# A change to a kernel

A Trainium2 kernel in raw Bass. Each change is traced through the code before it is run; then its result is given, and at the end why.

## The inputs

From the reference program:

~~~python
D_MODEL = 1024
BATCH = 1
SEQ = 512
DEPTH = 2
DEC_BATCH = 8
DEC_SEQ = 8
PAST_LEN = 1024
PAGE_SIZE = 128
N_META = 16
N_A = DEPTH // 2
N_B = DEPTH - N_A
RET_HEADS = 4
RET_DK = D_MODEL // RET_HEADS
RET_DV = 2 * D_MODEL // RET_HEADS
RET_IN_WIDTH = 2 * RET_HEADS * RET_DK + 2 * RET_HEADS * RET_DV
RET_CHUNK = 128
ROPE_BASE = 10000.0
FOX_HEADS = 16
FOX_DH = D_MODEL // FOX_HEADS
FOX_SCALE = FOX_DH ** -0.5
Q_BLOCK = 128
D_FF = 4 * D_MODEL
EPS = 1e-6
MASK_VALUE = -1e30
kernel_name = 'yoco_retention_fox_decoder'
_drawn_inputs = setup_inputs
def setup_inputs(seed: int = 0) -> dict:
    key = jax.random.key(seed)
    ks = jax.random.split(key, 24)
    f32 = jnp.float32
    n_pages = PAST_LEN // PAGE_SIZE
    n_used = DEC_BATCH * n_pages
    n_pool = n_used + n_used // 4
    def nrm(k, shape, scale=1.0):
        return jax.random.normal(k, shape, f32) * scale
    return {
        'x_prompt': nrm(ks[0], (BATCH, SEQ, D_MODEL)),
        'x_sample': nrm(ks[1], (DEC_BATCH, DEC_SEQ, D_MODEL)),
        'state_ret': nrm(ks[2], (N_A, DEC_BATCH, RET_HEADS, RET_DK, RET_DV), 0.5),
        'cache_k': nrm(ks[3], (n_pool, PAGE_SIZE, FOX_HEADS, FOX_DH)),
        'cache_v': nrm(ks[4], (n_pool, PAGE_SIZE, FOX_HEADS, FOX_DH)),
        'cache_logf': jax.nn.log_sigmoid(4.0 + nrm(ks[5], (n_pool, PAGE_SIZE, FOX_HEADS))),
        'page_table': jax.random.permutation(ks[6], n_pool)[:n_used].reshape(DEC_BATCH, n_pages).astype(jnp.int32),
        'meta': nrm(ks[7], (N_META, D_MODEL)),
        'g_attn': 1.0 + 0.02 * nrm(ks[8], (DEPTH, D_MODEL)),
        'g_mlp': 1.0 + 0.02 * nrm(ks[9], (DEPTH, D_MODEL)),
        'w_ret_in': nrm(ks[10], (N_A, D_MODEL, RET_IN_WIDTH), D_MODEL ** -0.5),
        'w_ret_out': nrm(ks[11], (N_A, RET_HEADS * RET_DV, D_MODEL), (RET_HEADS * RET_DV) ** -0.5),
        'g_kv': 1.0 + 0.02 * nrm(ks[12], (D_MODEL,)),
        'w_kvf': nrm(ks[13], (D_MODEL, 2 * D_MODEL + FOX_HEADS), D_MODEL ** -0.5),
        'b_f': jax.random.uniform(ks[14], (FOX_HEADS,), f32, 2.0, 6.0),
        'g_k': 1.0 + 0.02 * nrm(ks[15], (FOX_DH,)),
        'w_fox_qg': nrm(ks[16], (N_B, D_MODEL, 2 * D_MODEL), D_MODEL ** -0.5),
        'g_q': 1.0 + 0.02 * nrm(ks[17], (N_B, FOX_DH)),
        'w_fox_out': nrm(ks[18], (N_B, D_MODEL, D_MODEL), D_MODEL ** -0.5),
        'w_mlp_up': nrm(ks[19], (DEPTH, D_MODEL, D_FF), D_MODEL ** -0.5),
        'w_mlp_down': nrm(ks[20], (DEPTH, D_FF, D_MODEL), D_FF ** -0.5),
    }
def setup_inputs(seed=0):
    import zlib
    import numpy as np
    out = dict(_drawn_inputs(seed))
    spreads = {}
    factors = {'cache_logf': 7.772, 'g_kv': 2.862, 'g_k': 3.017, 'g_q': 8.0}
    for name, (base, spread) in spreads.items():
        noise = np.random.default_rng([zlib.crc32(name.encode()), seed]).standard_normal(out[name].shape)
        drawn = base * np.exp(spread * noise) if base else spread * noise
        out[name] = __import__('jax').numpy.asarray(drawn.astype(out[name].dtype))
    for name, factor in factors.items():
        out[name] = (out[name] * factor).astype(out[name].dtype)
    return out
~~~

## The kernel

This version passes the check below. Parts that the changes do not touch are left out, as marked.

~~~python
from contextlib import ExitStack
import numpy as np
import concourse.bass as bass
from concourse import mybir
F32 = mybir.dt.float32
F32R = mybir.dt.float32r
I32 = mybir.dt.int32
ALU = mybir.AluOpType
ACT = mybir.ActivationFunctionType
AX = mybir.AxisListType.X
P = 128
D = 1024
KT = D // P
NSAMP, NMETA, NPROMPT = 64, 16, 512
T = NSAMP + NMETA + NPROMPT
HF = T // 2
SW = T // 4
L0 = NMETA
HL2 = (T - L0) // 2
SL2 = (T - L0) // 4
W0 = NSAMP + NMETA
DB, DS = 8, 8
RH, DK, DV = 4, 256, 512
FH, DH = 16, 64
# ... lines 25 to 30 left out
BW = 256
# ... lines 32 to 36 left out
    at, out = 0, {}
# ... lines 38 to 68 left out
    diff = i[None, :] - i[:, None]
# ... lines 70 to 114 left out
class Blk:
    def __init__(self, c, half=0):
        self.c, self.half = c, half
    def __add__(self, j):
        return Blk(self.c + j, self.half)
    @property
    def n(self):
        return self.c + 2 * self.half
    @property
    def slot(self):
        return self.c % 2
    @property
    def uses(self):
        return self.c // 2 + 1 + self.half
class Tally:
    def __init__(self, sem):
        self.sem, self.base, self.k = sem, 0, 0
# ... lines 132 to 136 left out
        self.before, self.base, self.k = self.base + self.k, self.base + self.k + per * i, 0
# ... lines 138 to 140 left out
N_RET = 4
N_MLP0 = N_RET + 10 * (RH - 1) + 6
N_Q = N_MLP0 + 32
# ... lines 144 to 146 left out
N_V = N_K + 4
N_OUT = N_V + 4
N_MLP1 = N_OUT + 4
N_END = N_MLP1 + 32
def program(nc, io):
    ctx = ExitStack()
    with ctx:
        def sem(name):
            return ctx.enter_context(nc.semaphore(name))
        PS = ctx.enter_context(nc.psum_tensor("PS", [P, 8, 512], F32))
# ... lines 157 to 159 left out
        def place(name, shape, at, dt=F32):
            n = 4
            for s in shape[1:]:
                n *= s
            n = (n + 31) // 32 * 32
            assert at + n <= arena_bytes, (name, at, n)
            return nc.alloc_sbuf_tensor_at(name, shape, dt, offset=base + at), at + n
        X, at = place("X", [P, KT, T], 0)
        WR = []
        WH = []
        WL = []
        for s in range(2):
            t_, at = place(f"w_raw{s}", [P, KT * BW], at)
            WR.append(t_)
        W_AT = []
        for s in range(2):
            W_AT.append(at)
            t_, at = place(f"w_hi{s}", [P, KT * BW], at, F32R)
            WH.append(t_)
            t_, at = place(f"w_lo{s}", [P, KT * BW], at, F32R)
            WL.append(t_)
        CK, at = place("c_keep_sb", [P, KEEP_N], at)
        GN, at = place("gains", [P, 5, KT], at)
        GK, at = place("gain_k", [P, 2], at)
        BF, at = place("b_f_sb", [FH, 1], at)
        R0 = at
        XH, at = place("x_hi", [P, KT, T], R0, F32R)
        XL, at = place("x_lo", [P, KT, T], at, F32R)
        R1 = at
        TT, at = place("temps", [P, 2, T], R1)
        TT4 = TT[:].rearrange("p a (b n) -> p (a b) n", b=2)
        RR, at = place("rms", [P, T], at)
        RX, at = place("inv_root", [P, T], at)
        RC, at = place("inv_root_col", [P, 8], at)
        R2 = at
        CR, at = place("c_ret_sb", [P, RET_N], R2)
        Q, at = place("ret_q", [P, 2, T], at)
        K, at = place("ret_k", [P, 2, T], at)
        QD, at = place("ret_q_decayed", [P, 2, T], at)
        V, at = place("ret_v", [P, 5, DV], at)
        G, at = place("ret_gate", [P, 4, T], at)
        O, at = place("ret_o", [P, 4, T], at)
        S, at = place("ret_state", [P, 2, DV], at)
        KS, at = place("sample_k_parts", [96, DB, DK], at, F32R)
        KM, _ = place("meta_k_decayed", [W0, DK], R1)
        KD, at = place("k_decayed", [P, 4, DK], at)
        AT, at = place("scores_t", [P, 4, P], at)
        AT0, at = place("scores_t_w0", [W0, W0], at)
        Y0 = at
        YH, at = place("y_hi", [P, 4, T], Y0, F32R)
        YL, at = place("y_lo", [P, 4, T], at, F32R)
        SB = []
        at = Y0
        for s in range(4):
            t_, at = place(f"sample_state{s}", [P, 2, DV], at)
            SB.append(t_)
        VS, _ = place("sample_v_parts", [96, 2, DV], Y0 + 2 * 4 * 4 * T, F32R)
# ... lines 217 to 223 stand in the diff
        TQ, at = place("fox_q_tok", [P, 5, D], TQ0)
        TK0 = at
        TK, at = place("fox_k_tok", [P, 5, D], TK0)
        LF, at = place("logf", [FH, T], at)
        CU, at = place("cum_parts", [P, NKEY], at, F32R)
        CL, at = place("sample_cum", [P, SK], at)
        CF, at = place("c_fox_sb", [P, FOX_N], at)
        NSR, at = place("negsel_r", [P, FH], at, F32R)
        GKB, at = place("gain_k_row", [P, DH], at)
        NM, at = place("neg_max", [P, 4], at)
        SM, at = place("row_sum", [P, 4], at)
        RM, at = place("row_inv", [P, 4], at)
        LS, at = place("sample_logf", [P, NSAMP], at)
        LFO, a2 = place("logf_tok", [P, 5, FH], R1 + 4 * D)
        SS, a2 = place("sum_squares", [P, 5, FH], a2)
        assert a2 <= R1 + 8 * T
        PT1, at = place("page_table_row", [1, DB * NPAGE], at, I32)
        PT2, at = place("page_table_col", [DB * NPAGE, 1], at, I32)
        LFP, at = place("logf_pages", [DB * NPAGE, PAGE * FH], TK0)
        LFK, at = place("logf_keys", [P, NPAGE, DB, FH], at)
        KTT, _ = place("fox_k_t", [P, KT, T], R0 + 4 * KT * T)
        PTS, at = place("probs_t", [P, 2, 4 * P], R0)
        PP, at = place("probs", [P, 2 * NKEY], at)
        PTM, at = place("probs_t_meta", [2 * NMETA, P], at)
        PB, at = place("sample_probs", [P, SK], at)
        PSN, at = place("sample_probs_t_new", [NSAMP, P], at)
        OX, at = place("o_by_head", [P, 4, DH], at)
        OS, at = place("o_tok", [P, DH], at)
        KN, at = place("new_k_t", [P, 8, NSAMP], at)
        assert at <= R0 + 4 * KT * T
        VM, _ = place("meta_v_by_head", [2 * NMETA, KT, P], R1)
        KNS, _ = place("new_k_rows", [P, 512], R1 + 8 * T)
        KP, at = place("k_page_t", [P, NTURN, 8, P], TK0)
        PSM, at = place("sample_probs_t", [P, 8, P], at)
        W_RAW_AT = 4 * KT * T
        QB, _ = place("q_blocks", [P, 8, DB, 32], W_RAW_AT + 4 * KT * BW * (N_OUT % 2))
# ... lines 260 to 265 left out
        YO, _ = place("y_tokens", [P, 5, D], R0)
        FYH, at = place("fox_y_hi", [P, KT, T], R2 + 2 * 4 * KT * T + 4 * 4 * HF, F32R)
        FYL, at = place("fox_y_lo", [P, KT, T], at, F32R)
# ... lines 269 to 286 left out
        raw_in = [sem("raw_in0"), sem("raw_in1")]
        hi_done = sem("hi_done")
        lo_done = sem("lo_done")
        unit_ready = sem("unit_ready")
        evac_done = sem("evac_done")
# ... lines 292 to 295 left out
        root_done = sem("root_done")
# ... lines 297 to 325 left out
        yhi_done = sem("yhi_done")
        ylo_done = sem("ylo_done")
# ... lines 328 to 333 stand in the diff
        f_exp = sem("f_exp")
        f_ln = sem("f_ln")
# ... lines 336 to 407 left out
        def part(w, n):
            w = w[:].rearrange("p (t n) -> p t n", t=KT)
            return w[:, :, 0:FH] if isinstance(n.n, int) and n.n == N_F else w
        def by_row(src):
            n = src.shape[1] // 2
# ... lines 413 to 420 stand in the diff
        def live(j):
            return 0 <= j < NPAIR
# ... lines 423 to 429 left out
        def _(sp):
            def weights(n, src, kt=KT, cols=BW):
                sp.wait_ge(lo_done, n.n + 1)
                sp.dma_start(WR[n.slot][:, 0:kt * cols].rearrange("p (t n) -> p t n", t=kt), src) \
                    .then_inc(raw_in[n.slot], 16)
# ... lines 435 to 455 left out
            for i in range(2):
# ... lines 457 to 459 left out
                sp.dma_start(XT[NSAMP:W0, 0, c], io["meta"][:, c]).then_inc(x_tok_in[i], 16)
# ... lines 461 to 463 left out
            sp.dma_start(CR[:], io["c_ret"]).then_inc(const_in, 16)
# ... lines 465 to 476 left out
            def mlp(n0, l):
                with sp.Fori(0, 4) as c:
                    n = Blk(n0, 4 * c)
                    for j in range(4):
                        weights(n + j, w_up[l][:, :, bass.ds(D * c + BW * j, BW)])
                    for j in range(4):
# ... lines 483 to 489 stand in the diff
            with nc.allow_non_contiguous_dma(reason="the gain of the keys, on every partition"):
                sp.dma_start(GKB[:], io["g_k"].rearrange("(o d) -> o d", o=1).to_broadcast([P, DH])) \
                    .then_inc(fox_in, 16)
            for j in range(8):
                weights(Blk(N_Q + j), w_qg[:, :, BW * j:BW * j + BW])
            n = Blk(N_F)
            sp.wait_ge(lo_done, n.n + 1)
            sp.dma_start(WR[n.slot][:].rearrange("p (t n) -> p t n", t=KT)[:, :, 0:FH], w_kvf[:, :, 2 * D:2 * D + FH]) \
                .then_inc(raw_in[n.slot], 16)
            for j in range(8):
                weights(Blk(N_K + j), w_kvf[:, :, BW * j:BW * j + BW])
            sp.wait_ge(fox_in, 16 * 4)
# ... lines 502 to 513 left out
            def k_next(b, p):
                if b < DB:
                    sp.wait_ge(k_turned, NPAGE * b + p + 1)
# ... lines 517 to 528 left out
            for b in range(DB + 1):
                for p in range(4):
                    k_next(b, p)
                if b == DB:
                    sp.wait_ge(ss_ready, DB)
# ... lines 534 to 537 left out
            sp.wait_ge(v_used, NPAGE * DB)
# ... lines 539 to 542 left out
            for w in range(5):
                sp.wait_ge(yo_done, 2 * (w + 1))
                if w == 0:
                    y = io["y_sample"].rearrange("b s d -> (b s) d")
                    sp.dma_start(y[L0:NSAMP], YO[0:NSAMP - L0, 0, :]).then_inc(y_out, 16)
                    sp.dma_start(y[0:L0], YO[NSAMP - L0:NSAMP, 0, :]).then_inc(y_out, 16)
                else:
                    sp.dma_start(io["y_prompt"][0, P * (w - 1):P * w, :], YO[:, w, :]).then_inc(y_out, 16)
            sp.wait_ge(y_out, 16 * 6)
        @block.gpsimd
        def _(pool):
            pool.sem_inc(lo_done, 2)
            def split(n):
# ... lines 556 to 574 stand in the diff
            def bank(n, m, hf, late=False):
                return PS[:, 4 * n.slot + 2 * m + hf, 0:HL2 if late else HF]
            def begin(n):
                pe.wait_ge(lo_done, n.n + 3)
                pe.wait_ge(evac_done, n.n + 1)
            def unit(n, xh, xl, kt=KT, tile=None, sums=None, end=None, late=False):
                begin(n)
                wh, wl = WH[n.slot], WL[n.slot]
                for t in range(kt):
                    if tile:
                        tile(t)
                    if sums is not None and t == kt - 1:
                        norm_sum(sums, n)
                    for m in range(2):
                        for hf in range(2):
                            cols = slice(L0 + HL2 * hf, L0 + HL2 * hf + HL2) if late else slice(HF * hf, HF * hf + HF)
                            w = slice(BW * t + P * m, BW * t + P * m + P)
                            o = bank(n, m, hf, late)
                            pe.matmul(o, wh[:, w], xh[:, t, cols], start=(t == 0), stop=False)
                            pe.matmul(o, wh[:, w], xl[:, t, cols], start=False, stop=False)
                            last = pe.matmul(o, wl[:, w], xh[:, t, cols], start=False, stop=(t == kt - 1))
# ... lines 596 to 601 stand in the diff
                else:
                    pe.wait_ge(tok_done, 5)
                for w in range(5):
# ... lines 605 to 615 left out
            def unit_tok(n, tile=None, after=None, end=None):
                begin(n)
                wh, wl = WH[n.slot], WL[n.slot]
                def products(w, t, start):
# ... lines 620 to 626 left out
                    return pe.matmul(o, XH[:, t, tok], wl[:, c], start=False, stop=(t == KT - 1),
                                     skip_group_check=skip)
# ... lines 629 to 642 left out
            def norm_sum(f, n):
                pe.wait_ge(sq_used, KT * (f + 1))
                a, w = (L0, SL2) if f == 3 else (0, SW)
                for i in range(4):
                    c = slice(a + w * i, a + w * i + w)
                    last = pe.matmul(PS[:, 4 * n.slot + i, HF:HF + w], ck("ones"), RR[:, c], start=False, stop=True,
                                     skip_group_check=True)
# ... lines 650 to 654 left out
            def normed(p):
                return lambda t: pe.wait_ge(xlo_done, KT * p + t + 1)
# ... lines 657 to 792 left out
            def ret_out(n, h):
                unit(n, YH, YL, kt=DV // P, tile=lambda t: pe.wait_ge(ylo_done, 4 * h + t + 1))
# ... lines 795 to 802 left out
                ret_out(n + 6, h)
            n = Blk(N_RET + 10 * (RH - 1))
# ... lines 805 to 824 stand in the diff
                if t == KT - 1:
                    pe.wait_ge(sq_used, KT * 3)
                    for hf in range(2):
                        pe.matmul(PS[:, 3 + 4 * hf, 0:HF], ck("ones"), RR[:, HF * hf:HF * hf + HF], start=True, stop=True)
# ... lines 829 to 832 left out
            def cached_logf(w):
                if w == 0:
                    pe.wait_ge(logf_in, 16)
                    pe.wait_ge(root_done, roots_before(2) + 3)
# ... lines 837 to 892 left out
            def scores(j):
# ... lines 894 to 905 left out
                for par in range(2):
                    pe.matmul(parts(par)[0], sel(par), CU[:, NMETA:NMETA + m], start=True, stop=False,
                              skip_group_check=True)
# ... lines 909 to 1067 left out
            pe.wait_ge(pv_evac, NPAIR)
            pe.wait_ge(ot_done, 2 * DB)
            unit(Blk(N_OUT), FYH, FYL, tile=lambda t: pe.wait_ge(fylo_done, t + 1), late=True)
# ... lines 1071 to 1077 stand in the diff
                    if k >= 8:
                        pe.wait_ge(yo_done, k - 7)
                    for t in range(4):
                        last = pe.transpose(PS[0:n, k % 8, P * t:P * t + P], X[:, 4 * half + t, a:a + n], ident)
                    last.then_inc(yo_ready, 1)
        @block.scalar
        def _(act):
            def w_hi(n):
# ... lines 1086 to 1091 stand in the diff
                act.wait_ge(done, before + 1)
                act.activation(RR[:], RR[:], ACT.Exp, scale=-0.5).then_inc(done, 1)
            def norm_root(f, rows, cols=None):
                act.wait_ge(sums_ready, f + 1)
                if f != 2:
                    act.wait_ge(unit_ready, [0, N_MLP0, None, N_MLP1][f] + 3)
                parts = len(rows) if isinstance(rows, list) else 1
                for i in range(parts):
                    src = rows[i] if parts > 1 else rows
                    dst = RX[:, HF * i:HF * i + HF] if parts > 1 else RX[:, L0 if f == 3 else 0:T].rearrange("p (a n) -> p a n", n=rows.shape[2])
                    act.activation(dst, src, ACT.Ln, scale=1.0 / D, bias=ck("eps")).then_inc(root_done, 1)
                if cols is not None:
# ... lines 1104 to 1110 stand in the diff
                c = slice(L0 if p == 4 else 0, T)
                act.activation(XH[:, t, c], X[:, t, c], ACT.Copy, scale=GN[:, k, t:t + 1]).then_inc(xhi_done, 1)
            def squares(f, t):
                i = KT * f + t
                if i >= 2:
# ... lines 1116 to 1123 stand in the diff
                    squares(f, t)
            with nc.allow_non_contiguous_dma(reason="the gains, a few KB"):
                for k, g in enumerate((io["g_attn"][0:1], io["g_mlp"][0:1], io["g_kv"].rearrange("(o d) -> o d", o=1),
# ... lines 1127 to 1134 left out
            def x_copy(t):
                act.wait_ge(x_turned, t + 1)
                act.activation(X[:, t, 0:T - P], PS[:, 4 + 2 * (t % 2), 0:T - P], ACT.Copy).then_inc(x_built, 1)
# ... lines 1138 to 1157 left out
            def retention(n, h, last_head=False):
# ... lines 1159 to 1178 left out
                for g in range(2):
                    act.wait_ge(ks_high, 2 * h + g + 1)
                    src, dst = slice(32 * g, 32 * g + 32), slice(32 - 32 * g, 64 - 32 * g)
# ... lines 1182 to 1211 left out
                for v in range(4):
# ... lines 1213 to 1216 left out
                    act.activation(YH[:, v, :], O[:, v, :], ACT.Copy).then_inc(yhi_done, 1)
            with act.Fori(0, RH - 1) as h:
                n = Blk(N_RET, 5 * h)
                retention(n, h)
                for j in range(8):
                    w_hi(n + 4 + j)
            n = Blk(N_RET + 10 * (RH - 1))
# ... lines 1224 to 1253 stand in the diff
            norm_root(2, [PS[:, 3, 0:HF], PS[:, 7, 0:HF]], PS[:, 3, HF:HF + 5])
            for j in range(4):
                w_hi(Blk(N_Q + 2 + j))
            def by_head(k):
                sq = TT[:].rearrange("p a n -> p (a n)")[:, 0:D]
                for w in range(5):
                    if w == 0:
                        act.wait_ge(evac_done, (N_K if k else N_Q) + 6)
                    if k or w:
                        act.wait_ge(sqt_used, 5 * k + w)
                    act.activation(sq, [TQ, TK][k][:, w, :], ACT.Square).then_inc(sqt_done, 1)
                act.wait_ge(sqt_used, 5 * k + 5)
                act.activation(SS[:], SS[:], ACT.Sqrt, scale=1.0 / DH, bias=ck("eps")).then_inc(hroot_done, 1)
            def gate_sigmoid(j):
                act.wait_ge(evac_done, N_G + j + 3)
                g = GG[:, 2 * j:2 * j + 2, :]
                act.activation(g, g, ACT.Sigmoid).then_inc(gate_done, 1)
            def turn_q(t):
                act.wait_ge(tok_turned, t + 1)
                act.activation(TQ[:, 0:4, P * t:P * t + P], PS[:, 3, :].rearrange("p (w n) -> p w n", w=4), ACT.Copy,
                               scale=GK[:, 1:2])
# ... lines 1275 to 1399 left out
            for t in range(KT):
                act.activation(FYH[:, t, L0:T], GG[:, t, L0:T], ACT.Copy).then_inc(fyhi_done, 1)
            act.wait_ge(v_used, NPAGE * DB)
# ... lines 1403 to 1409 stand in the diff
                n = LATE[k // 2][1]
                act.wait_ge(yo_ready, k + 1)
                act.activation(YO[0:n, k // 2, 512 * (k % 2):512 * (k % 2) + 512], PS[0:n, k % 8, :], ACT.Copy) \
# ... lines 1413 to 1415 left out
        def _(dve):
            dve.sem_inc(evac_done, 2)
            dve.sem_inc(s_stored, 16)
# ... lines 1419 to 1421 left out
            def add_squares(f, t):
                dve.wait_ge(sq_done, KT * f + t + 1)
                c = slice(L0 if f == 3 else 0, T)
                if t == 1:
                    dve.tensor_tensor(RR[:, c], TT[:, 0, c], TT[:, 1, c], ALU.add).then_inc(sq_used, 2)
                if t > 1:
                    dve.wait_ge(sq_used, KT * f + t)
                    dve.tensor_tensor(RR[:, c], RR[:, c], TT[:, t % 2, c], ALU.add).then_inc(sq_used, 1)
            def x_low(p, k, t):
                dve.wait_ge(xhi_done, KT * p + t + 1)
                c = slice(L0 if p == 4 else 0, T)
                dve.scalar_tensor_tensor(XL[:, t, c], X[:, t, c], GN[:, k, t:t + 1], XH[:, t, c].bitcast(F32), ALU.mult,
                                         ALU.subtract).then_inc(xlo_done, 1)
            def next_tiles(p, k, f, j):
                for t in (2 * j, 2 * j + 1):
                    x_low(p, k, t)
                for t in (2 * j, 2 * j + 1):
                    add_squares(f, t)
# ... lines 1440 to 1443 left out
            def begin(n):
                dve.wait_ge(unit_ready, n.n + 3)
                dve.wait_ge(evac_done, n.n + 2)
# ... lines 1447 to 1485 left out
            def gate(n, h, js=range(2)):
                for j in js:
# ... lines 1488 to 1490 left out
                    src = PS[:, 4 * m.slot:4 * m.slot + 4, 0:HF].rearrange("p (m a) n -> p m a n", a=2)
                    dve.tensor_tensor(g, src, by_row(RX[:]), ALU.mult).then_inc(evac_done, 1)
            def retention(n, h, last_head=False):
# ... lines 1494 to 1509 left out
                for g in range(2):
                    rows = slice(32 * g, 32 * g + 32)
                    src = PS[rows, 4, 0:DK].rearrange("p (o n) -> p o n", o=1).to_broadcast([32, 4, DK])
# ... lines 1513 to 1515 left out
                up = PS[:, 6:8, :]
# ... lines 1517 to 1567 left out
            def residual(n, j, late=False):
                begin(n)
                x = halves2(X[:, 2 * j:2 * j + 2, :], late)
                src = PS[:, 4 * n.slot:4 * n.slot + 4, 0:HL2 if late else HF].rearrange("p (m a) n -> p m a n", a=2)
                dve.tensor_tensor(x, src, x, ALU.add).then_inc(evac_done, 1)
            for t in range(KT):
                dve.wait_ge(x_turned, t + 1)
                dve.tensor_copy(X[:, t, T - P:T], PS[:, 5 + 2 * (t % 2), 0:P]).then_inc(x_built4, 1)
# ... lines 1576 to 1588 left out
            with dve.Fori(0, RH - 1) as h:
# ... lines 1590 to 1593 left out
                for j in range(4):
                    residual(n + 6 + j, j)
            step.leave(PER_HEAD, RH - 1)
            n = Blk(N_RET + 10 * (RH - 1))
            retention(n, RH - 1, last_head=True)
# ... lines 1599 to 1633 stand in the diff
            roots(2)
            ones = ck("one")
            def evac_tok(n, dst, j):
                begin(n)
                c = slice(BW * j, BW * j + BW)
                scaled_tok(dst, c, n.slot).then_inc(evac_done, 1)
# ... lines 1640 to 1673 left out
            def gate_evac(j):
# ... lines 1675 to 1677 left out
                src = PS[:, 4 * n.slot:4 * n.slot + 4, 0:HF].rearrange("p (m a) n -> p m a n", a=2)
# ... lines 1679 to 1840 left out
~~~

## The check

Each version is built for the chip and then run in the instruction-level simulator with its race detector on. The run must end, and the outputs must be finite and agree with the reference within bounds. A version can fail by a data race, a semaphore race, a deadlock, NaN or inf, wrong values, a read of memory that it has not written, or a refusal by the build. The simulator fills memory that was never written with NaN and refuses most reads of bytes that still belong to an earlier tile.

## Change 1, to the kernel above

~~~diff
--- before.py
+++ after.py
@@ -217,7 +217,26 @@
         XT, _ = place("x_tokens", [P, 5, D], R2 + 12000)
         HH, at = place("hidden_hi", [P, KT, T], R2, F32R)
         HL, at = place("hidden_lo", [P, KT, T], at, F32R)
-        HT, at = place("hidden_tmp", [P, 2, 2, HF], at)
+        HT = []
+        for s in range(2):
+            t_, at = place(f"hidden_tmp{s}", [P, 2, 2, HF], at)
+            HT.append(t_)
+        X_DIFF, _ = place("x_diff3", [P, KT, T], R0 + 4 * KT * T)
+        TH, TL, T_SIDE, T_RAW = [], [], [], []
+        for s in range(3):
+            t_, a2 = place(f"x_diff_hi{s}", [P, 4, HF], at if s else R1, F32R)
+            TH.append(t_)
+            T_SIDE.append(place(f"x_diff_side{s}", [P, 4, HF], a2 - 4 * 4 * HF)[0])
+            t_, at = place(f"x_diff_lo{s}", [P, 4, HF], a2 if s else at, F32R)
+            TL.append(t_)
+            T_RAW.append(place(f"x_diff{s}", [P, 4, HF], at - 4 * 4 * HF)[0])
+        SXH, SXL, S_RAW = [], [], []
+        for s in range(2):
+            t_, at = place(f"w_sum_hi{s}", [P, 3, 4, P], at, F32R)
+            SXH.append(t_)
+            t_, at = place(f"w_sum_lo{s}", [P, 3, 4, P], at, F32R)
+            SXL.append(t_)
+            S_RAW.append(place(f"w_sum{s}", [P, 3, 4, P], at - 4 * 3 * 4 * P)[0])
         GG, at = place("fox_gate", [P, KT, T], R2)
         VV, at = place("fox_v", [P, 5, D], at)
         TQ0 = at
@@ -328,6 +347,20 @@
         sqh_done = sem("sqh_done")
         hhi_done = sem("hhi_done")
         hlo_done = sem("hlo_done")
+        relu_done = sem("relu_done")
+        x_added = sem("x_added")
+        wsum_done = sem("wsum_done")
+        wsum_hi_done = sem("wsum_hi_done")
+        wsum_lo_done = sem("wsum_lo_done")
+        lo_by_dve = sem("lo_by_dve")
+        prod_ready = sem("prod_ready")
+        prod_read = sem("prod_read")
+        first_copied = sem("first_copied")
+        relu0_done = sem("relu0_done")
+        sum_done = sem("sum_done")
+        diff_step = sem("diff_step")
+        diff_hi_done = sem("diff_hi_done")
+        diff_lo_done = sem("diff_lo_done")
         y_out = sem("y_out")
         fox_in = sem("fox_in")
         f_neg = sem("f_neg")
@@ -413,8 +446,12 @@
             return src.rearrange("p (o a n) -> p o a n", o=1, a=2).to_broadcast([P, 2, 2, n])
         def halves2(tiles, late):
             return tiles[:, :, L0 if late else 0:T].rearrange("p m (a n) -> p m a n", a=2)
-        def hidden_tmp(late):
-            return HT[:, :, :, 0:HL2 if late else HF]
+        def hidden_tmp(j, late):
+            return HT[j % 2][:, :, :, 0:HL2 if late else HF]
+        def token_half(hf, late):
+            return slice(L0 + HL2 * hf, L0 + HL2 * hf + HL2) if late else slice(HF * hf, HF * hf + HF)
+        def quarter(w, m, kk):
+            return w[:].rearrange("p (t m n) -> p t m n", t=KT, m=2)[:, 4 * kk:4 * kk + 4, m, :]
         NPAIR = 4 * KT
         def pair_at(b, i):
             return 4 * b + i - 2
@@ -483,7 +520,7 @@
                         weights(n + 4 + j, w_dn[l][:, bass.ds(c, 1), :, BW * j:BW * j + BW]
                                 .rearrange("p o t n -> p (o t) n"))
             mlp(N_MLP0, 0)
-            sp.wait_ge(unit_ready, N_MLP0 + 10)
+            sp.wait_ge(unit_ready, N_MLP0 + 30)
             sp.dma_start(PT2[:], io["page_table"].rearrange("b (p o) -> (b p) o", o=1)).then_inc(fox_in, 16)
             sp.dma_start(PT1[:], io["page_table"].rearrange("(o b) p -> o (b p)", o=1)).then_inc(fox_in, 16)
             sp.dma_start(CF[:], io["c_fox"]).then_inc(fox_in, 16)
@@ -556,19 +593,28 @@
                 pool.wait_ge(hi_done, n.n + 1)
                 lo, raw, hi = (part(w[n.slot], n) for w in (WL, WR, WH))
                 pool.tensor_tensor(lo, raw, hi.bitcast(F32), ALU.subtract).then_inc(lo_done, 1)
-            with pool.Fori(0, N_Q // 2) as i:
+            def mlp(n0, l):
+                with pool.Fori(0, 4) as i:
+                    split(Blk(n0, i))
+                    split(Blk(n0 + 1, i))
+                with pool.Fori(0, 3) as i:
+                    for j in range(4):
+                        pool.wait_ge(lo_by_dve, 12 * l + 4 * i + j + 1)
+                        pool.sem_inc(lo_done, 1)
+                    for j in range(4, 8):
+                        split(Blk(n0 + 8 + j, 4 * i))
+            with pool.Fori(0, N_MLP0 // 2) as i:
                 split(Blk(0, i))
                 split(Blk(1, i))
+            mlp(N_MLP0, 0)
             pool.wait_ge(fox_in, 16 * 4)
             pool.indirect_dma_start(LFP[:], None, io["cache_logf"].rearrange("n k h -> n (k h)"),
                                     bass.IndirectOffsetOnAxis(ap=PT2[:, 0:1], axis=0)).then_inc(logf_in, 16)
             for j in range(N_Q, N_OUT):
                 split(Blk(j))
-            for j in range(2):
+            for j in range(4):
                 split(Blk(N_OUT + j))
-            with pool.Fori(0, (N_END - N_OUT - 2) // 2) as i:
-                split(Blk(N_OUT + 2, i))
-                split(Blk(N_OUT + 3, i))
+            mlp(N_MLP1, 1)
         @block.tensor
         def _(pe):
             pe.sem_inc(unit_ready, 2)
@@ -596,6 +642,36 @@
                     if end:
                         end(t, last)
                 last.then_inc(unit_ready, 1)
+            def unit_by_sums(n, k, late):
+                begin(n)
+                banks = [bank(n, m, hf, late) for m in range(2) for hf in range(2)]
+                w = HL2 if late else HF
+                def product(o, wh, wl, xh, xl, first):
+                    for t in range(4):
+                        pe.matmul(o, wh[:, t], xh[:, t], start=first and t == 0, stop=False, skip_group_check=True)
+                        pe.matmul(o, wh[:, t], xl[:, t], start=False, stop=False, skip_group_check=True)
+                        last = pe.matmul(o, wl[:, t], xh[:, t], start=False, stop=(t == 3), skip_group_check=True)
+                    return last
+                def plain(m, kk):
+                    return quarter(WH[n.slot], m, kk), quarter(WL[n.slot], m, kk)
+                def summed(s):
+                    return SXH[n.slot][:, s], SXL[n.slot][:, s]
+                def tokens(kk, hf):
+                    c = token_half(hf, late)
+                    return XH[:, 4 * kk:4 * kk + 4, c], XL[:, 4 * kk:4 * kk + 4, c]
+                def diff(s):
+                    return TH[s][:, :, 0:w], TL[s][:, :, 0:w]
+                product(banks[0], *plain(0, 0), *tokens(0, 0), True).then_inc(prod_ready, 1)
+                pe.wait_ge(wsum_lo_done, k + 1)
+                product(banks[1], *summed(1), *diff(1), True).then_inc(prod_ready, 1)
+                product(banks[2], *summed(0), *diff(2), True).then_inc(prod_ready, 1)
+                product(banks[3], *plain(1, 0), *diff(0), True).then_inc(prod_ready, 1)
+                pe.wait_ge(first_copied, k + 1)
+                product(banks[0], *plain(0, 1), *tokens(1, 0), False).then_inc(prod_ready, 1)
+                pe.wait_ge(prod_read, 2 * k + 1)
+                product(banks[2], *plain(1, 1), *tokens(0, 1), False).then_inc(prod_ready, 1)
+                pe.wait_ge(prod_read, 2 * k + 2)
+                product(banks[3], *summed(2), *tokens(1, 1), False).then_inc(unit_ready, 1)
             def turn_q(t):
                 if t:
                     pe.wait_ge(tok_evac, t)
@@ -805,20 +881,22 @@
             retention(n, RH - 1, last_head=True)
             ret_out(n + 2, RH - 1)
             def mlp(n0, l):
-                def chunk(n, c, first=False):
-                    late = l == 1
-                    if first:
-                        unit(n, XH, XL, tile=normed(4 if l else 1), sums=3 if l else 1, late=late)
-                    else:
-                        unit(n, XH, XL, late=late)
+                late = l == 1
+                def down(n, kh):
+                    unit(n, HH, HL, tile=lambda t: pe.wait_ge(hlo_done, kh + t // 2 + 1), late=late)
                     for j in range(1, 4):
-                        unit(n + j, XH, XL, late=late)
-                    unit(n + 4, HH, HL, tile=lambda t: pe.wait_ge(hlo_done, 16 * l + 4 * c + t // 2 + 1), late=late)
-                    for j in range(1, 4):
-                        unit(n + 4 + j, HH, HL, late=late)
-                chunk(Blk(n0), 0, True)
-                with pe.Fori(1, 4) as c:
-                    chunk(Blk(n0, 4 * c), c)
+                        unit(n + j, HH, HL, late=late)
+                n = Blk(n0)
+                unit(n, XH, XL, tile=normed(4 if l else 1), sums=3 if l else 1, late=late)
+                for j in range(1, 4):
+                    unit(n + j, XH, XL, late=late)
+                down(n + 4, 16 * l)
+                pe.wait_ge(diff_lo_done, 4 * l + 4)
+                with pe.Fori(0, 3) as i:
+                    n = Blk(n0 + 8, 4 * i)
+                    for j in range(4):
+                        unit_by_sums(n + j, 12 * l + 4 * i + j, late)
+                    down(n + 4, 16 * l + 4 * i + 4)
             mlp(N_MLP0, 0)
             def fox_sums(t):
                 normed(2)(t)
@@ -1071,7 +1149,7 @@
             for j in range(1, 4):
                 unit(Blk(N_OUT + j), FYH, FYL, late=True)
             mlp(N_MLP1, 1)
-            pe.wait_ge(evac_done, N_END + 2)
+            pe.wait_ge(x_added, 32)
             for w, (a, n) in enumerate(LATE):
                 for half in range(2):
                     k = 2 * w + half
@@ -1086,6 +1164,14 @@
                 act.wait_ge(raw_in[n.slot], 16 * n.uses)
                 act.wait_ge(unit_ready, n.n + 1)
                 act.activation(part(WH[n.slot], n), part(WR[n.slot], n), ACT.Copy).then_inc(hi_done, 1)
+            def w_hi_summed(n, k):
+                act.wait_ge(raw_in[n.slot], 16 * n.uses)
+                act.wait_ge(unit_ready, n.n + 1)
+                act.wait_ge(wsum_done, 4 * k + 2)
+                act.activation(WH[n.slot][:], WR[n.slot][:], ACT.Copy).then_inc(hi_done, 1)
+            def sums_hi(n, k):
+                act.wait_ge(wsum_done, 4 * k + 4)
+                act.activation(SXH[n.slot][:], S_RAW[n.slot][:], ACT.Copy).then_inc(wsum_hi_done, 1)
             def inverse_root(sums, width, done, before):
                 act.activation(RR[:].rearrange("p (a n) -> p a n", a=2), sums, ACT.Ln, scale=1.0 / width,
                                bias=ck("eps")).then_inc(done, 1)
@@ -1104,7 +1190,7 @@
                     act.activation(RC[:, 0:5], cols, ACT.Ln, scale=1.0 / D, bias=ck("eps")).then_inc(root_done, 1)
                 act.wait_ge(root_done, roots_before(f) + roots_of(f) - (2 if cols is not None else 1))
                 live = RX[:, L0 if f == 3 else 0:T]
-                act.activation(live, live, ACT.Exp, scale=-0.5).then_inc(root_done, 1)
+                act.activation(live, live, ACT.Exp, scale=-1.0 if f in (1, 3) else -0.5).then_inc(root_done, 1)
                 if cols is not None:
                     act.activation(RC[:, 0:5], RC[:, 0:5], ACT.Exp, scale=-0.5).then_inc(root_done, 1)
             def x_high(p, k, t):
@@ -1116,8 +1202,7 @@
                     act.wait_ge(sq_used, i - 1)
                 c = slice(L0 if f == 3 else 0, T)
                 act.activation(TT[:, t % 2, c], X[:, t, c], ACT.Square).then_inc(sq_done, 1)
-            def next_tiles(p, k, f, n, j):
-                act.wait_ge(evac_done, n.n + 3)
+            def next_tiles(p, k, f, j):
                 for t in (2 * j, 2 * j + 1):
                     x_high(p, k, t)
                 for t in (2 * j, 2 * j + 1):
@@ -1224,30 +1309,72 @@
             retention(n, RH - 1, last_head=True)
             for j in range(4):
                 w_hi(n + 4 + j)
-                next_tiles(1, 1, 1, n + 2 + j, j)
+                act.wait_ge(evac_done, (n + 2 + j).n + 3)
+                next_tiles(1, 1, 1, j)
             def mlp(n0, l):
                 late = l == 1
-                def up(n, k, j):
-                    w_hi(n + 2)
+                def hidden(n, j, kh, k=None):
+                    tmp = hidden_tmp(j, late)
                     act.wait_ge(evac_done, n.n + 3)
                     if j == 0:
                         act.wait_ge(unit_ready, n.n + 2)
-                    act.activation(halves2(HH[:, 2 * j:2 * j + 2, :], late), hidden_tmp(late), ACT.Square) \
-                        .then_inc(hhi_done, 1)
-                with act.Fori(0, 3) as c:
-                    n = Blk(n0, 4 * c)
+                    if k is not None:
+                        three = tmp.rearrange("p m a n -> p (m a) n")[:, 1:4]
+                        act.activation(three, three, ACT.Relu).then_inc(relu_done, 1)
+                        act.wait_ge(relu_done, k + 1)
+                    act.activation(halves2(HH[:, 2 * j:2 * j + 2, :], late), tmp, ACT.Square).then_inc(hhi_done, 1)
+                    act.activation(tmp, tmp, ACT.Square).then_inc(sqh_done, 1)
+                def chunk(n, kh, k, last):
                     for j in range(4):
-                        up(n + j, 16 * l + 4 * c, j)
-                    for j in range(4):
-                        w_hi(n + 4 + j + 2)
-                n = Blk(n0 + 24)
+                        m = n + j
+                        tmp = hidden_tmp(j, late)
+                        first = PS[:, 4 * m.slot, 0:HL2 if late else HF]
+                        if j < 3:
+                            w_hi_summed(m + 1, k + j + 1)
+                        else:
+                            w_hi(m + 1)
+                        act.wait_ge(hlo_done, kh + j - 1)
+                        if j == 1:
+                            act.wait_ge(x_added, kh)
+                        act.wait_ge(prod_ready, 6 * (k + j) + 1)
+                        act.activation(tmp[:, 1, 0], first, ACT.Copy).then_inc(first_copied, 1)
+                        if j < 3:
+                            sums_hi(m + 1, k + j + 1)
+                        if j:
+                            hidden(n + (j - 1), j - 1, kh + j - 1, k + j - 1)
+                        act.wait_ge(prod_ready, 6 * (k + j) + 5)
+                        act.activation(tmp[:, 0, 0], first, ACT.Relu).then_inc(relu0_done, 1)
+                    for j in range(4, 8):
+                        if j < 7 or last:
+                            if n.c + j + 1 < N_END:
+                                w_hi(n + j + 1)
+                        else:
+                            w_hi_summed(n + 8, k + 4)
+                            sums_hi(n + 8, k + 4)
+                        if j == 4:
+                            hidden(n + 3, 3, kh + 3, k + 3)
+                        if last and l == 0:
+                            act.wait_ge(x_added, kh + j - 3)
+                            next_tiles(2, 3, 2, j - 4)
+                    if last and l == 0:
+                        w_hi(n + 9)
+                n = Blk(n0)
                 for j in range(4):
-                    up(n + j, 16 * l + 12, j)
-                for j in range(4):
-                    if n.c + 4 + j + 2 < N_END:
-                        w_hi(n + 4 + j + 2)
-                    if l == 0:
-                        next_tiles(2, 3, 2, n + 4 + j, j)
+                    w_hi(n + j + 2)
+                    hidden(n + j, j, 16 * l + j)
+                w_hi(n + 6)
+                w_hi(n + 7)
+                act.wait_ge(diff_step, 10 * l + 10)
+                for s in range(3):
+                    act.activation(TH[s][:, :, 0:HL2 if late else HF], T_RAW[s][:, :, 0:HL2 if late else HF],
+                                   ACT.Copy).then_inc(diff_hi_done, 1)
+                c = token_half(1, late)
+                act.activation(XH[:, 0:4, c], X_DIFF[:, 0:4, c], ACT.Copy).then_inc(diff_hi_done, 1)
+                w_hi_summed(n + 8, 12 * l)
+                sums_hi(n + 8, 12 * l)
+                with act.Fori(0, 2) as i:
+                    chunk(Blk(n0 + 8, 4 * i), 16 * l + 4 * i + 4, 12 * l + 4 * i, False)
+                chunk(Blk(n0 + 24), 16 * l + 12, 12 * l + 8, True)
             norm_root(1, PS[:, 4 * (N_MLP0 % 2):4 * (N_MLP0 % 2) + 4, HF:HF + SW])
             act.wait_ge(s_stored, 16 * RH + 16)
             mlp(N_MLP0, 0)
@@ -1403,7 +1530,8 @@
             w_hi(Blk(N_OUT + 1))
             for j in range(4):
                 w_hi(Blk(N_OUT + 2 + j))
-                next_tiles(4, 4, 3, Blk(N_OUT + j), j)
+                act.wait_ge(evac_done, N_OUT + j + 3)
+                next_tiles(4, 4, 3, j)
             norm_root(3, PS[:, 4 * (N_MLP1 % 2):4 * (N_MLP1 % 2) + 4, HF:HF + SL2])
             mlp(N_MLP1, 1)
             for k in range(10):
@@ -1599,35 +1727,131 @@
             for j in range(4):
                 residual(n + 2 + j, j)
                 next_tiles(1, 1, 1, j)
+            def weight_sums(n, k):
+                raw = WR[n.slot]
+                a11, a12, a21, a22 = (quarter(raw, m, kk) for m in range(2) for kk in range(2))
+                s3, s2, s4 = (S_RAW[n.slot][:, s] for s in range(3))
+                dve.wait_ge(raw_in[n.slot], 16 * n.uses)
+                dve.wait_ge(unit_ready, n.n + 1)
+                dve.tensor_tensor(s3, a11, a21, ALU.subtract).then_inc(wsum_done, 1)
+                dve.tensor_tensor(a21, a21, a22, ALU.add).then_inc(wsum_done, 1)
+                dve.wait_ge(wsum_done, 4 * k + 2)
+                dve.tensor_tensor(s2, a21, a11, ALU.subtract).then_inc(wsum_done, 1)
+                dve.wait_ge(wsum_done, 4 * k + 3)
+                dve.tensor_tensor(s4, a12, s2, ALU.subtract).then_inc(wsum_done, 1)
+            def weight_low(n):
+                dve.wait_ge(hi_done, n.n + 1)
+                dve.tensor_tensor(WL[n.slot][:], WR[n.slot][:], WH[n.slot][:].bitcast(F32), ALU.subtract) \
+                    .then_inc(lo_by_dve, 1)
+            def sums_low(n, k):
+                dve.wait_ge(wsum_hi_done, k + 1)
+                dve.tensor_tensor(SXL[n.slot][:], S_RAW[n.slot][:], SXH[n.slot][:].bitcast(F32), ALU.subtract) \
+                    .then_inc(wsum_lo_done, 1)
             def mlp(n0, l):
-                def chunk(c):
-                    n = Blk(n0, 4 * c)
-                    k = 16 * l + 4 * c
+                late = l == 1
+                w = HL2 if late else HF
+                def hidden_low(j, kh):
+                    dve.wait_ge(hhi_done, kh + 1)
+                    dve.wait_ge(sqh_done, kh + 1)
+                    dve.tensor_tensor(halves2(HL[:, 2 * j:2 * j + 2, :], late), hidden_tmp(j, late),
+                                      halves2(HH[:, 2 * j:2 * j + 2, :].bitcast(F32), late), ALU.subtract) \
+                        .then_inc(hlo_done, 1)
+                def added(n, j, k):
+                    begin(n)
+                    x = halves2(X[:, 2 * j:2 * j + 2, :], late)
+                    tmp = hidden_tmp(1, late)
+                    src = PS[:, 4 * n.slot:4 * n.slot + 4, 0:w].rearrange("p (m a) n -> p m a n", a=2)
+                    if j:
+                        dve.wait_ge(x_added, k)
+                    dve.tensor_tensor(tmp, src, by_row(RX[:, L0 if late else 0:T]), ALU.mult).then_inc(evac_done, 1)
+                    dve.wait_ge(evac_done, n.n + 3)
+                    dve.tensor_tensor(x, x, tmp, ALU.add).then_inc(x_added, 1)
+                def x_of(hi_lo, kk, hf):
+                    return hi_lo[:, 4 * kk:4 * kk + 4, token_half(hf, late)].bitcast(F32)
+                def diff_of(s):
+                    return T_RAW[s][:, :, 0:w]
+                def diff_by_two(s, x, y, at):
+                    t, u = diff_of(s), T_SIDE[s][:, :, 0:w]
+                    dve.tensor_tensor(t, x_of(XH, *x), x_of(XH, *y), ALU.subtract).then_inc(diff_step, 1)
+                    dve.tensor_tensor(u, x_of(XL, *x), x_of(XL, *y), ALU.subtract).then_inc(diff_step, 1)
+                    dve.wait_ge(diff_step, at + 2)
+                    dve.tensor_tensor(t, t, u, ALU.add).then_inc(diff_step, 1)
+                def diff_to_one(t, x, d, at):
+                    dve.wait_ge(diff_step, at)
+                    dve.tensor_tensor(t, x_of(XH, *x), d, ALU.subtract).then_inc(diff_step, 1)
+                    dve.wait_ge(diff_step, at + 1)
+                    dve.tensor_tensor(t, t, x_of(XL, *x), ALU.add).then_inc(diff_step, 1)
+                n = Blk(n0)
+                at = 10 * l
+                for j in range(4):
+                    m = n + j
+                    begin(m)
+                    src = PS[:, 4 * m.slot:4 * m.slot + 4, 0:w].rearrange("p (m a) n -> p m a n", a=2)
+                    dve.tensor_scalar(hidden_tmp(j, late), src, 0.0, None, ALU.max).then_inc(evac_done, 1)
+                    if j == 1:
+                        diff_by_two(0, (0, 1), (0, 0), at)
+                    if j == 2:
+                        diff_by_two(2, (1, 1), (0, 1), at + 3)
+                    if j == 3:
+                        diff_to_one(diff_of(1), (1, 1), diff_of(0), at + 6)
+                    hidden_low(j, 16 * l + j)
+                diff_to_one(X_DIFF[:, 0:4, token_half(1, late)], (1, 0), diff_of(1), at + 8)
+                added(n + 4, 0, 16 * l)
+                for s in range(3):
+                    dve.wait_ge(diff_hi_done, 4 * l + s + 1)
+                    dve.tensor_tensor(TL[s][:, :, 0:w], diff_of(s), TH[s][:, :, 0:w].bitcast(F32), ALU.subtract) \
+                        .then_inc(diff_lo_done, 1)
+                dve.wait_ge(diff_hi_done, 4 * l + 4)
+                dve.tensor_tensor(XL[:, 0:4, token_half(1, late)], X_DIFF[:, 0:4, token_half(1, late)], x_of(XH, 0, 1),
+                                  ALU.subtract) \
+                    .then_inc(diff_lo_done, 1)
+                added(n + 5, 1, 16 * l + 1)
+                added(n + 6, 2, 16 * l + 2)
+                weight_sums(n + 8, 12 * l)
+                weight_low(n + 8)
+                sums_low(n + 8, 12 * l)
+                added(n + 7, 3, 16 * l + 3)
+                def chunk(n, kh, k, last):
                     for j in range(4):
                         m = n + j
+                        b, c, d = (PS[:, 4 * m.slot + i, 0:w] for i in range(1, 4))
+                        tmp = hidden_tmp(j, late)
+                        u = k + j
+                        if j < 3:
+                            weight_sums(m + 1, u + 1)
+                        dve.wait_ge(first_copied, u + 1)
+                        dve.wait_ge(prod_ready, 6 * u + 2)
+                        dve.tensor_tensor(tmp[:, 0, 1], b, tmp[:, 1, 0], ALU.add).then_inc(sum_done, 1)
+                        if j < 3:
+                            weight_low(m + 1)
+                        dve.wait_ge(sum_done, 2 * u + 1)
+                        dve.wait_ge(prod_ready, 6 * u + 3)
+                        dve.tensor_tensor(tmp[:, 1, 1], c, tmp[:, 0, 1], ALU.add).then_inc(prod_read, 1)
+                        dve.wait_ge(prod_read, 2 * u + 1)
+                        dve.wait_ge(prod_ready, 6 * u + 4)
+                        dve.tensor_tensor(tmp[:, 1, 1], d, tmp[:, 1, 1], ALU.add).then_inc(prod_read, 1)
+                        if j < 3:
+                            sums_low(m + 1, u + 1)
+                        if j:
+                            hidden_low(j - 1, kh + j - 1)
+                        dve.wait_ge(prod_ready, 6 * u + 6)
+                        dve.tensor_tensor(tmp[:, 1, 0], c, tmp[:, 0, 1], ALU.add).then_inc(sum_done, 1)
+                        dve.wait_ge(relu0_done, u + 1)
                         begin(m)
-                        if j:
-                            dve.wait_ge(hhi_done, k + j)
-                            dve.wait_ge(hlo_done, k + j)
-                        late = l == 1
-                        src = PS[:, 4 * m.slot:4 * m.slot + 4, 0:HL2 if late else HF] \
-                            .rearrange("p (m a) n -> p m a n", a=2)
-                        tmp = hidden_tmp(late)
-                        dve.scalar_tensor_tensor(tmp, src, 0.0, by_row(RX[:, L0 if late else 0:T]), ALU.max, ALU.mult) \
-                            .then_inc(evac_done, 1)
-                        lo = halves2(HL[:, 2 * j:2 * j + 2, :], late)
-                        hi = halves2(HH[:, 2 * j:2 * j + 2, :].bitcast(F32), late)
-                        dve.wait_ge(hhi_done, k + j + 1)
-                        dve.tensor_tensor(tmp, tmp, tmp, ALU.mult).then_inc(sqh_done, 1)
-                        dve.wait_ge(sqh_done, k + j + 1)
-                        dve.tensor_tensor(lo, tmp, hi, ALU.subtract).then_inc(hlo_done, 1)
+                        dve.tensor_tensor(tmp[:, 0, 1], d, tmp[:, 0, 1], ALU.add).then_inc(evac_done, 1)
+                    hidden_low(3, kh + 3)
                     for j in range(4):
-                        residual(n + 4 + j, j, l == 1)
-                        if l == 0 and isinstance(c, int):
+                        if j == 3 and not last:
+                            weight_sums(n + 8, k + 4)
+                            weight_low(n + 8)
+                            sums_low(n + 8, k + 4)
+                        added(n + 4 + j, j, kh + j)
+                        if last and l == 0:
+                            dve.wait_ge(x_added, kh + j + 1)
                             next_tiles(2, 3, 2, j)
-                with dve.Fori(0, 3) as c:
-                    chunk(c)
-                chunk(3)
+                with dve.Fori(0, 2) as i:
+                    chunk(Blk(n0 + 8, 4 * i), 16 * l + 4 * i + 4, 12 * l + 4 * i, False)
+                chunk(Blk(n0 + 24), 16 * l + 12, 12 * l + 8, True)
             roots(1)
             dve.wait_ge(s_stored, 16 * RH + 16)
             mlp(N_MLP0, 0)
~~~

### Trace

1. The diff, hunk by hunk.
 - Layout: `HT` becomes two buffers. `X_DIFF`, `TH/TL`, `T_SIDE/T_RAW`, `SXH/SXL` and `S_RAW` are placed.
 - Fourteen semaphores are added. `hidden_tmp(j, late)`, `token_half` and `quarter` are new.
 - SP: the `fox_in` loads wait for `N_MLP0 + 30`.
 - Pool: `mlp` has 8 plain splits, then per chunk 4 forwarded `sem_inc(lo_done, 1)` and 4 splits.
 - PE: `unit_by_sums`, the new `mlp`, and `x_added >= 32` before the final transposes.
 - ACT: `w_hi_summed`, `sums_hi`, exponent scale -1.0 for f 1 and 3, `next_tiles` without its wait, `hidden`, `chunk`.
 - DVE: `weight_sums`, the lows, the differences, `added`, `chunk`.

2. Aliases. `TH[0]` is 4\*4\*296 = 4736 bytes at R1, exactly the size of `TT`. `T_SIDE[s]` lies on `TH[s]`, `T_RAW[s]` on `TL[s]`, `S_RAW[s]` on `SXL[s]`, and `X_DIFF` on `XL`. The chain from R2 is 37888 + 9472 + 4736 + 4\*4736 + 4\*6144 = 95616 bytes. R2 is 115712 plus the bytes of `CK`, so the end is 211328 plus `CK`. `KEEP_N` and `arena_bytes` are in omitted lines, so the total cannot be formed; 208 KiB would leave 1664 bytes for `CK`.

3. Algebra. With a(m,kk) and b(kk,hf): `s3 = a11-a21`, a21 becomes S1 = a21+a22, `s2 = S1-a11`, `s4 = a12-s2`. The differences are T1 = b12-b11, T3 = b22-b12, T2 = b22-T1, and `X_DIFF` = b21-T2. Banks first hold P1 = a11·b11, P6 = s2·T2, P7 = s3·T3, P5 = S1·T1. Bank 0 then adds a12·b21, bank 2 adds a22·(b21-T2), bank 3 adds s4·b22. DVE forms U2 = P6+P1, then P7+U2+P5 for (1,1), bank2+U2 for (1,0), bank3+U2 for (0,1). These are the four Winograd outputs, signs included.

4. Scaling. relu(r·u)² equals r²·relu(u)², and `scale=-1.0` gives r². `added` applies it per token after the linear down product. DVE still calls `roots(1)` before layer 0, so sums in PSUM are read before the slot is reused; the `roots` call for layer 1 is in omitted lines.

5. Accumulation. `start=first and t == 0` clears the bits only for the first product in each bank. The later product uses `start=False` on set bits and adds, as the Trainium skill's PSUM page states. Order: bank 0 is rewritten after `first_copied >= k+1`; bank 2 after `prod_read >= 2k+1`; bank 3 after `2k+2`. The reads at `6u+1..6u+6` match six `prod_ready` increments per unit. For u=0 they are 1 to 6; u=11 gives 67 to 72; layer 1 starts at 73.

6. Are the differences taken after PE has finished with the old `XH`? ACT overwrites `XH[:, 0:4, half 1]` after `diff_step >= 10l+10`. The steps are 3+3+2+2 = 10, and the last ones follow `begin(n0+3)`, so unit n0+3 is done. `X_DIFF` overwrites only `XL(0,1)`, last read by DVE before step 6, and the wait is `at + 8`. The `XL` low is in place, after `diff_hi_done >= 4l+4`. PE waits `diff_lo_done >= 4l+4`. This closes.

7. `HT` reuse. Chunk j=0 writes `HT[0]` after `hlo_done >= kh-1`, the previous chunk's j=2. Chunk j=1 writes `HT[1]` after `hlo_done >= kh` and `x_added >= kh`, covering the scratch use by `added`. `added(j=0)` needs unit n+4, whose tiles wait for `hlo_done` up to kh+4. `Square` reads tmp(0,0) after `evac_done`, and DVE waited `relu0_done` before that increment.

8. Same-engine overwrites with no wait: `a21` after `s3` read it, tmp(0,1) after the (1,0) sum read it, and ACT's second `Square` in place. Each is a write after an earlier read on one engine, by an instruction that itself reads the view it overwrites. Reads after writes all have waits: `wsum_done` 4k+2 and 4k+3, `sum_done` 2u+1, `prod_read` 2u+1, `relu_done`.

9. Weight slots. `weight_sums(n)` waits `raw_in` and `unit_ready n+1`, so unit n-2 has released `SXL`. ACT copies raw after 4k+2, when a21 is S1. SP reloads the slot after `lo_done`, which follows `lo_by_dve`. DVE produces 1+3 lows per chunk, 12 per layer, matching Pool's `12l+4i+j+1`.

10. `lo_done` has splits and forwarded `sem_inc` mixed. Can the forward for n0+8 precede the completion of `split(n0+7)`? `weight_low(n0+8)` depends on `hi_done`, on unit n0+6, and on raw data gated by lo(n0+6). None requires lo(n0+7). If `sem_inc` is taken by the sequencer, as the skill's PSUM page says of sequencer instructions, it need not wait for the running Pool subtraction. Yet the split could start once hi(n0+7) was done, after unit n0+5, and the forward needs all of unit n0+6 (96 matmuls) to end. By timing the split is well ahead, but no printed wait fixes it. This stays open as a semaphore-race risk.

11. Deadlock. ACT's order at n0 is w_hi 6, 7 (units n0+4, n0+5 done), differences, sums 8. DVE's `added(n0+4)` needs unit 4 only, and `diff_hi_done` comes after unit n0+5, which of the evacuations needs none past n0+3. In a chunk, DVE's `weight_sums(m+1)` needs unit m-1; ACT's matching high comes before its first copy; PE's first product needs neither. At the chunk boundary `weight_sums(n+8)` needs unit n+6 and lo(n+6), both available. The last chunk's `w_hi` n0+32 and n0+33 match the former range; layer 1 is stopped by `< N_END` and by `l == 0`. No cycle appears.

12. Other neighbours. The SP loads that land on `SXH/SXL` wait for `N_MLP0+30`, so unit n0+27 is done. `next_tiles(2,...)` writes `XH` and `TT` after `x_added >= kh+1`, which implies down unit n0+28 finished. `x_added` totals 16 per layer, 32 at the transposes. `HT[1]` falls on `FYH`, and it is written after unit N_MLP1+1. Each new DVE sum has one PSUM input.

13. Weighing. Algebra, counts and buffer lives close. What remains is the `lo_done` forward of step 10, with the unseen space total behind it. The riskiest new access is the overwrite of `XH` half 1, closed by `act.wait_ge(diff_step, 10 * l + 10)`. The forecast is a pass, with a semaphore race as the main alternative.

Verdict before the run: it passes the check (chance of passing: 66 in 100).

### Result

The version failed with a semaphore race.

~~~text
SemaphoreRace: Pool (I-2659) increments semaphore 112:lo_done from 50 to 51 and is not ordered after SP (I-17724)'s wait for it >= 50, which can be met by Pool (I-2646) (incremented it to 50) and also by this update: on hardware the wait may pass after either.
~~~

## Trying a fix

Step 10 found it: with `N_MLP0` 40, `split` of unit 47 brings `lo_done` to 50 (I-2646), and the forward for unit 48 brings 51 (I-2659). SP's wait for 50 admits either. Every forward, in both layers, must first wait for the previous count.

~~~diff
--- before.py
+++ after.py
@@ -600,4 +600,5 @@
                 with pool.Fori(0, 3) as i:
                     for j in range(4):
+                        pool.wait_ge(lo_done, Blk(n0 + 8 + j, 4 * i).n + 2)
                         pool.wait_ge(lo_by_dve, 12 * l + 4 * i + j + 1)
                         pool.sem_inc(lo_done, 1)
~~~

`lo_done` starts at 2, so units below n make it n + 2. Pool now reaches 50 before it forwards unit 48, which orders the increment to 51 after the one that SP counts; later chunks follow the same count. The wait needs only Pool's earlier work, so it closes no cycle. A fault hidden behind the first, or the error bounds of the seven-product scheme, remains the main risk. Chance of passing: 82 in 100.

The patched version passed the check.

The passing run bears out the order supplied for `lo_done`, in the simulator; the patched version was not run on a chip. The patch cures the fault. It gives up forwarding a count while the preceding `split` still runs. "Every forward, in both layers, must first wait" is too strong: the forwards of `j` 1 to 3 follow the first on Pool's sequencer, so only the first of each four needs the wait.

## Why change 1 failed

An increment that a wait did not count is safe when ordered after that wait or after the counted increments; the forward had neither order. As step 10 has it, a `sem_inc` taken by the sequencer need not wait for the Pool subtraction that is still running. Before the change, every increment after the initial 2 was attached to a Pool subtraction. A chip could be harmed by an early reload or stale low parts; not run.

The trace in hindsight. Step 10 found the pair, then let timing outweigh it: "By timing the split is well ahead, but no printed wait fixes it." The second half decides the case, since the check fails on missing order. Step 10 never placed a waiter, such as SP's `sp.wait_ge(lo_done, n.n + 1)`, beside the pair, and step 13 forecast a pass.

The timing claim was also unchecked for the later pairs. Before the first forward of a layer, ACT still makes four difference copies after `w_hi(n + 7)`, but between two calls of `chunk`, with n the first block of the earlier one, `w_hi_summed(n + 8, k + 4)` follows at once. Where the raw data of block n+7 comes late there, that of block n+8 has come as well and unit n+6 has already ended, the split of n+7 can still be running while ACT copies block n+8. The DVE subtraction that the forward waits for has two SBUF inputs, so it may then be held by the port that DVE shares with Pool; that is contention, not an order that the program gives.

Step 9's release of the raw slot through `lo_by_dve` was incomplete for the same reason: a forwarded count could stand in for the other slot's split.

To carry over. When a change forwards another engine's completion with a bare `sem_inc` on a semaphore that compute instructions also increment, find what orders the forward after the preceding compute increment, or after every wait that counts that increment but not the forward; with neither, count it as a semaphore race, whatever the expected timing.
